# A change to a kernel

A Trainium2 kernel in raw Bass. Each change is traced through the code before it is run; then its result is given, and at the end why.

## The inputs

From the reference program:

~~~python
D_MODEL = 1024
BATCH = 1
SEQ = 2048
DEPTH = 1
DEC_BATCH = 8
DEC_SEQ = 4
PAST_LEN = 4096
PAGE_SIZE = 128
R_HEADS = 8
R_HEAD_DIM = 64
R_WIDTH = R_HEADS * R_HEAD_DIM
DECAY_RANK = 64
ICLR_RANK = 64
SHIFT_WIDTH = 3 * R_WIDTH + DECAY_RANK + ICLR_RANK
GN_EPS = 64e-5
A_HEADS = 8
A_KV_HEADS = 2
A_HEAD_DIM = 64
A_WIDTH = A_HEADS * A_HEAD_DIM
A_GROUP = A_HEADS // A_KV_HEADS
KV_WIDTH = A_KV_HEADS * A_HEAD_DIM
IDX_HEADS = 8
IDX_DIM = 32
TOPK_MAX = 256
Q_BLOCK = 128
PLE_DIM = 256
RMS_EPS = 1e-6
SPLITS = (SHIFT_WIDTH, R_WIDTH, A_WIDTH, KV_WIDTH, KV_WIDTH, IDX_HEADS * IDX_DIM, IDX_DIM, IDX_HEADS, A_WIDTH, D_MODEL, D_MODEL)
N_IN_COLS = SHIFT_WIDTH + R_WIDTH + 2 * A_WIDTH + 2 * KV_WIDTH + IDX_HEADS * IDX_DIM + IDX_DIM + IDX_HEADS + 2 * D_MODEL
kernel_name = "rwkv7_dsa_gated_hybrid_step"
_drawn_inputs = setup_inputs
def setup_inputs(seed: int = 0) -> dict:
    key = jax.random.key(seed)
    ks = jax.random.split(key, 32)
    f32 = jnp.float32
    nrm = lambda i, shape, scale: jax.random.normal(ks[i], shape, f32) * scale
    n_pages = PAST_LEN // PAGE_SIZE
    n_used = DEC_BATCH * n_pages
    n_phys = (n_used * 5) // 4
    perm = jax.random.permutation(ks[0], n_phys)
    page_table = perm[:n_used].reshape(DEC_BATCH, n_pages).astype(jnp.int32)
    return {
        'x_prompt': nrm(1, (BATCH, SEQ, D_MODEL), 1.0),
        'x_sample': nrm(2, (DEC_BATCH, DEC_SEQ, D_MODEL), 1.0),
        'p_prompt': nrm(3, (DEPTH, BATCH, SEQ, PLE_DIM), 1.0),
        'p_sample': nrm(4, (DEPTH, DEC_BATCH, DEC_SEQ, PLE_DIM), 1.0),
        'state_rwkv': nrm(5, (DEPTH, DEC_BATCH, R_HEADS, R_HEAD_DIM, R_HEAD_DIM), 0.5),
        'state_shift': nrm(6, (DEPTH, DEC_BATCH, SHIFT_WIDTH), 1.0),
        'cache_kv': nrm(7, (DEPTH, n_phys, PAGE_SIZE, 2, A_KV_HEADS, A_HEAD_DIM), 1.0),
        'cache_idx_k': nrm(8, (DEPTH, n_phys, PAGE_SIZE, IDX_DIM), 1.0),
        'page_table': page_table,
        'g_pre': 1.0 + nrm(9, (DEPTH, D_MODEL), 0.1),
        'w_in': nrm(10, (DEPTH, D_MODEL, N_IN_COLS), D_MODEL ** -0.5),
        'mu_shift': jax.random.uniform(ks[11], (DEPTH, SHIFT_WIDTH), f32),
        'w0': nrm(12, (DEPTH, R_WIDTH), 0.5),
        'w2': nrm(13, (DEPTH, DECAY_RANK, R_WIDTH), DECAY_RANK ** -0.5),
        'a0': nrm(14, (DEPTH, R_WIDTH), 0.1),
        'a2': nrm(15, (DEPTH, ICLR_RANK, R_WIDTH), ICLR_RANK ** -0.5),
        'k_k': 1.0 + nrm(16, (DEPTH, R_WIDTH), 0.1),
        'k_a': 1.0 + nrm(17, (DEPTH, R_WIDTH), 0.1),
        'r_k': nrm(18, (DEPTH, R_HEADS, R_HEAD_DIM), 0.1),
        'lnx_g': 1.0 + nrm(19, (DEPTH, R_WIDTH), 0.1),
        'lnx_b': nrm(20, (DEPTH, R_WIDTH), 0.01),
        'w_out_rwkv': nrm(21, (DEPTH, R_WIDTH, D_MODEL), R_WIDTH ** -0.5),
        'w_out_dsa': nrm(22, (DEPTH, A_WIDTH, D_MODEL), A_WIDTH ** -0.5),
        'w_out': nrm(23, (DEPTH, D_MODEL, D_MODEL), D_MODEL ** -0.5),
        'g_post': 1.0 + nrm(24, (DEPTH, D_MODEL), 0.1),
        'w_ple': nrm(25, (DEPTH, PLE_DIM, D_MODEL), PLE_DIM ** -0.5),
        'w_ple_gate': nrm(26, (DEPTH, D_MODEL, D_MODEL), D_MODEL ** -0.5),
    }
def setup_inputs(seed=0):
    import zlib
    import numpy as np
    out = dict(_drawn_inputs(seed))
    spreads = {}
    factors = {'k_k': 2.72, 'lnx_b': 8.0}
    for name, (base, spread) in spreads.items():
        noise = np.random.default_rng([zlib.crc32(name.encode()), seed]).standard_normal(out[name].shape)
        drawn = base * np.exp(spread * noise) if base else spread * noise
        out[name] = __import__('jax').numpy.asarray(drawn.astype(out[name].dtype))
    for name, factor in factors.items():
        out[name] = (out[name] * factor).astype(out[name].dtype)
    return out
~~~

## The kernel

This version passes the check below. Parts that the changes do not touch are left out, as marked.

~~~python
import concourse.bass as bass
import concourse.mybir as mybir
import numpy as np
from contextlib import ExitStack
F32 = mybir.dt.float32
BF16 = mybir.dt.bfloat16
I32 = mybir.dt.int32
U8 = mybir.dt.uint8
ALU = mybir.AluOpType
ACT = mybir.ActivationFunctionType
AX = mybir.AxisListType
D, T, PL = 1024, 2048, 256
SB, ST, PAST, PAGE = 8, 4, 4096, 128
NS = SB * ST
RH, HD, RW, SHIFT = 8, 64, 512, 1664
AH, KVH, G = 8, 2, 4
# ... lines 17 to 19 left out
P = 128
KD = D // P
NT = T // P
TG = T // 512
HT_W = T + NS
CG, CW = 5, HT_W // 5
# ... lines 26 to 48 left out
        self.eng, self.sem, self.n = eng, sem, 0
# ... lines 50 to 63 left out
class Stage:
# ... lines 65 to 69 left out
    def __exit__(self, *a):
        done = self.ctx.__exit__(*a)
# ... lines 72 to 74 left out
    def sb(self, name, shape, dt=F32):
        return self.ctx.enter_context(self.nc.sbuf_tensor(f"{self.name}_{name}", shape, dt))
    def ps(self, name, shape=(P, 512), dt=F32):
        return self.ctx.enter_context(self.nc.psum_tensor(f"{self.name}_{name}", list(shape), dt))
    def sem(self, name):
        self.used.append(self.nc.alloc_semaphore(f"{self.name}_{name}"))
# ... lines 81 to 90 left out
NA, NBB = len(A_BLOCKS), len(B_BLOCKS)
# ... lines 92 to 103 left out
    for _, _, width in index_units():
        for _ in range(2):
# ... lines 106 to 110 left out
def stage_front(nc, t, k, h_t, z_t, z_s, w_idx, w_idx_s, scores, part):
    NPG = PAST // PAGE
    NPH = t["cache_idx_k"].shape[1]
    with Stage(nc, "fro") as s:
# ... lines 115 to 138 left out
        wcol, sel = s.sb("wcol", [P, 2]), s.sb("sel", [P, 2, NS])
# ... lines 140 to 149 left out
        ssq_ok, rms_ok, rstd_ok, scaled, turned, put = (s.sem(n) for n in ("ssq_ok", "rms_ok", "rstd_ok", "scaled", "turned", "put"))
# ... lines 151 to 174 left out
        def load_w(eng, dst, j, sem):
            col, width = block_columns(j)
# ... lines 177 to 289 left out
        def _(pe):
# ... lines 291 to 307 left out
            for g in range(CG):
                pe.wait_ge(put, 2 * min(NT + 1, -(-CW * (g + 1) // P)))
                for i, j in enumerate(A_BLOCKS):
                    e, width = NA * g + i, block_columns(j)[1]
# ... lines 312 to 405 left out
        def _(act):
# ... lines 407 to 422 left out
            def evict(e, j, g):
                width = block_columns(j)[1]
# ... lines 425 to 487 left out
            total = CG * (NA + NBB)
            for i in range(3):
                act.wait_ge(stored[i], 16 * len(range(i, total, 3)))
        @block.vector
        def _(dve):
# ... lines 493 to 498 left out
            def invert(n):
                m = size(n)
                dve.wait_ge(rms_ok, n + 1)
                dve.reciprocal(rstd[0:m, n:n + 1], rms[0:m, n:n + 1]).then_inc(rstd_ok, 1)
            invert(0)
            for n in range(NT + 1):
# ... lines 505 to 507 left out
                dve.wait_ge(turned, n + 1)
# ... lines 509 to 539 left out
            for g in range(2):
                dve.tensor_scalar(sel[:, g, :], sel[:, g, :], wcol[:, g:g + 1], None, ALU.mult).then_inc(sel_ok, 1)
# ... lines 542 to 619 left out
            def mask(sc, n, th, left):
                chain.link(dve.tensor_scalar(tie[:, 0:n], sc, th, None, ALU.is_equal))
                chain.link(dve.tensor_tensor_scan(rank[:, 0:n], tie[:, 0:n], tie[:, 0:n], 0.0, ALU.add, ALU.max))
                chain.link(dve.scalar_tensor_tensor(tie[:, 0:n], rank[:, 0:n], left, tie[:, 0:n], ALU.is_le, ALU.mult))
                chain.link(dve.scalar_tensor_tensor(sc, sc, th, tie[:, 0:n], ALU.is_gt, ALU.add))
                chain.link(dve.tensor_scalar(sc, sc, -1.0, -LOW, ALU.add, ALU.mult))
# ... lines 626 to 646 left out
class RwkvFeatures:
# ... lines 648 to 696 left out
    def inverse_norm(self, dve, it):
        dve.wait_ge(self.f_sqrt, it + 1)
        dve.reciprocal(self.norm[:, :, :], self.norm[:, :, :]).then_inc(self.f_inv, 1)
# ... lines 700 to 718 left out
    def squash(self, act, it):
        act.wait_ge(self.f_xs, it + 1)
        act.activation(self.tza[0:64, :], self.xs[0:64, 12, :], ACT.Tanh).then_inc(self.f_tanh, 1)
        act.activation(self.tza[64:P, :], self.xs[64:P, 12, :], ACT.Copy).then_inc(self.f_tanh, 1)
# ... lines 723 to 752 left out
class GroupNorm:
    def __init__(self, s, k, m):
        self.k, self.m = k, m
        E = [P, 4, m]
        self.y, self.ysq, self.mean, self.gate, self.gth, self.bias = (
            s.sb("g_" + n, E) for n in ("y", "ysq", "mean", "gate", "gth", "bias"))
# ... lines 759 to 773 left out
    def half_tanh(self, act, it, zg):
        act.activation(self.gth[:, :, :], zg, ACT.Tanh, scale=0.5).then_inc(self.g_th, 1)
        act.wait_ge(self.g_th, it + 1)
        act.activation(self.gth[:, :, :], self.gth[:, :, :], ACT.Copy, scale=0.5).then_inc(self.g_half, 1)
# ... lines 778 to 783 left out
    def silu(self, dve, it, zg):
        dve.wait_ge(self.g_half, it + 1)
        dve.scalar_tensor_tensor(self.gate[:, :, :], self.gth[:, :, :], 0.5, zg, ALU.add, ALU.mult).then_inc(self.g_sil, 1)
# ... lines 787 to 791 left out
    def inverse(self, dve, it):
        dve.wait_ge(self.g_std, it + 1)
        dve.reciprocal(self.mean[:, :, :], self.mean[:, :, :]).then_inc(self.g_inv, 1)
    def add_bias(self, eng, it, bonus):
        eng.tensor_tensor(self.bias[:, :, :], bonus, self.par("lnx_b"), ALU.add).then_inc(self.g_bias, 1)
    def finish(self, eng, it, out):
        y = self.y[:, :, :]
        eng.wait_ge(self.g_inv, it + 1)
        eng.tensor_tensor(y, y, self.mean[:, :, :], ALU.mult).then_inc(self.g_n, 1)
        eng.wait_ge(self.g_n, it + 1)
        eng.tensor_tensor(y, y, self.par("lnx_g"), ALU.mult).then_inc(self.g_g, 1)
        eng.wait_ge(self.g_g, it + 1)
        eng.wait_ge(self.g_bias, it + 1)
        eng.tensor_tensor(y, y, self.bias[:, :, :], ALU.add).then_inc(self.g_b, 1)
        eng.wait_ge(self.g_b, it + 1)
        eng.wait_ge(self.g_sil, it + 1)
        eng.tensor_tensor(out, y, self.gate[:, :, :], ALU.mult).then_inc(self.g_out, 1)
# ... lines 809 to 812 left out
def stage_rwkv(nc, t, k, z_t, y_t):
    C = 32
    NC = P // C
    BLK = 2 * NC
    with Stage(nc, "rwk") as s:
        E = [P, 4, P]
# ... lines 819 to 825 left out
        zg = [s.sb(f"zg{i}", E) for i in range(2)]
# ... lines 827 to 832 left out
        kb, kbz = (s.sb(n, [P, 2, 4, P]) for n in ("kb", "kbz"))
# ... lines 834 to 850 left out
        y_2, g_th, gate, y_out = (s.sb(n, E) for n in ("y_2", "g_th", "gate", "y_out"))
# ... lines 852 to 856 left out
        x1_ok, pm_ok, mixed, tanhed, kr_ok, squared, k_summed, clamped = (
            s.sem(n) for n in ("x1_ok", "pm_ok", "mixed", "tanhed", "kr_ok", "squared", "k_summed", "clamped"))
# ... lines 859 to 878 left out
        h_w0, h_a0, h_ka, c_ka, _, h_b = (half[:, i, :] for i in range(6))
# ... lines 880 to 900 left out
        def _(sp):
            sp.dma_start(w2a2[0:64, :], t["w2"][0]).then_inc(loaded, 16)
            sp.dma_start(w2a2[64:P, :], t["a2"][0]).then_inc(loaded, 16)
            for m in range(NT + 4):
# ... lines 905 to 915 left out
                if e >= 0:
                    if e >= 2:
                        sp.wait_ge(gate_ok, e - 1)
                    sp.dma_start(zg[e % 2][:, :, :], g_rows[:, :, e * P + 1:e * P + 1 + P]).then_inc(zg_in[e % 2], 16)
# ... lines 920 to 928 left out
        def _(pool):
# ... lines 930 to 959 left out
            def receptance(m):
# ... lines 961 to 964 left out
                pool.tensor_tensor(rk[:, :, :], xs[m % 2][:, 0:4, :], kb[:, 0, :, :], ALU.mult).then_inc(rk_ok, 1)
# ... lines 966 to 979 left out
            def put_out(e):
# ... lines 981 to 984 left out
                pool.tensor_tensor(y_out[:, :, :], y_2[:, :, :], gate[:, :, :], ALU.mult).then_inc(y_out_ok, 1)
# ... lines 986 to 1015 left out
        def _(pe):
            def low_rank(m):
                pe.wait_ge(tanhed, m + 1)
# ... lines 1019 to 1085 left out
            def square(m, r):
# ... lines 1087 to 1094 left out
                for b in range(BLK):
                    for p in range(4):
                        w = rows(p)
                        if r == 0:
                            src, at = low[w, b, :], slice(64 * b, 64 * b + C)
                        elif r < 4:
                            src, at = ta[r % 2][w, b, :, :].rearrange("p i c -> p (i c)"), slice(64 * b, 64 * b + 64)
                        else:
                            src, at = ta[r % 2][w, b, 1, :], slice(64 * b + C, 64 * b + 64)
# ... lines 1104 to 1173 left out
            for n in ROUNDS:
                loop, inverse, features = there(n), there(n + 1), there(n + 2)
# ... lines 1176 to 1233 left out
        def _(act):
# ... lines 1235 to 1244 left out
            def squash(m):
# ... lines 1246 to 1248 left out
                act.activation(tza[:, :], xs[m % 2][0:64, 12, :], ACT.Tanh).then_inc(tanhed, 1)
# ... lines 1250 to 1295 left out
            def spread_norms(m):
# ... lines 1297 to 1299 left out
                act.activation(rnb[:, :, :], nrm[:, :, None].to_broadcast([P, 8, HD]), ACT.Copy).then_inc(rnb_ok, 1)
            def take_values(m):
# ... lines 1302 to 1304 left out
                act.activation(v_tok[m % 3][:, :, :], xx[:, 0, :].rearrange("p (c f) -> p c f", c=NC), ACT.Copy).then_inc(v_ok, 1)
            def take_keys(m):
# ... lines 1307 to 1309 left out
                act.activation(k_tok[m % 2][:, :, :], xx[:, 1, :].rearrange("p (c f) -> p c f", c=NC), ACT.Copy).then_inc(k_ok, 1)
            def take_rates(m):
                act.wait_ge(b_turned, m + 1)
                act.activation(b_tok[m % 2][:, :, :], xx[:, 1, :].rearrange("p (c f) -> p c f", c=NC), ACT.Copy, scale=-0.5).then_inc(b_ok, 1)
# ... lines 1314 to 1317 left out
            def take_bonus(m):
# ... lines 1319 to 1321 left out
                act.activation(flat(bs[:, :, :]), xx[:, 0, :], ACT.Copy, scale=0.5).then_inc(bs_ok, 1)
            def take_q(n, c):
                m = NC * n + c
                act.wait_ge(q_ok, m + 1)
                act.activation(q_tok[m % 2][:, :, :], qy[:, :, 0:64], ACT.Copy).then_inc(q_copied, 1)
            def take_y(n, c):
# ... lines 1328 to 1331 left out
                act.activation(y_tok[n % 2][:, c, :, :], qy[:, :, 128:192], ACT.Copy).then_inc(y_copied, 1)
# ... lines 1333 to 1340 left out
            def gate_tanh(e):
# ... lines 1342 to 1344 left out
                act.activation(g_th[:, :, :], zg[e % 2][:, :, :], ACT.Tanh, scale=0.5).then_inc(gth_ok, 1)
            act.wait_ge(set_up, 1)
            for n in ROUNDS:
                loop, inverse, features, inputs, norm = there(n), there(n + 1), there(n + 2), there(n + 3), there(n - 1)
# ... lines 1349 to 1403 left out
            act.activation(s_out[:, :, :], xx[0:HD, 0, :].rearrange("p (a c) -> p a c", a=4), ACT.Copy).then_inc(s_copied, 1)
        @block.vector
        def _(dve):
# ... lines 1407 to 1447 left out
            def invert(m):
                dve.wait_ge(rooted, m + 1)
                dve.reciprocal(nrm[:, :], nrm[:, :]).then_inc(inverted, 1)
            def unit_key(m):
# ... lines 1452 to 1460 left out
                dve.scalar_tensor_tensor(kb[:, 1, :, :], th_a[:, :, :], 1.0, kk[:, :, :], ALU.add, ALU.mult).then_inc(kka_ok, 1)
            def mixed_key(m):
# ... lines 1463 to 1465 left out
                dve.tensor_tensor(kb[:, 0, :, :], xs[m % 2][:, 4:8, :], mix[:, :, :], ALU.mult).then_inc(kx_ok, 1)
# ... lines 1467 to 1481 left out
            def mask(m):
                dve.wait_ge(grammed, m + 1)
                if m >= 2:
                    dve.wait_ge(y_ok, NC * (m - 1))
                for e in range(2):
                    dve.tensor_tensor(gram[m % 2][:, e, :, :, :, :].rearrange("p c i a t -> p c (i a t)"),
                                      zz[:, e, :].rearrange("p (c t) -> p c t", c=NC), mask4[:, None, :].to_broadcast([P, NC, P]), ALU.mult)\
                       .then_inc(masked, 1)
# ... lines 1490 to 1540 left out
            def invert_y(e):
                dve.wait_ge(dev_ok, e + 1)
                dve.reciprocal(y_var[:, :], y_var[:, :]).then_inc(idev_ok, 1)
# ... lines 1544 to 1555 left out
            def gate_y(e):
# ... lines 1557 to 1559 left out
                dve.scalar_tensor_tensor(gate[:, :, :], g_th[:, :, :], 1.0, zg[e % 2][:, :, :], ALU.add, ALU.mult).then_inc(gate_ok, 1)
            for n in ROUNDS:
                loop, inverse, features, inputs, norm = there(n), there(n + 1), there(n + 2), there(n + 3), there(n - 1)
# ... lines 1563 to 1622 left out
class MergeWeights:
    def __init__(self, nc, t, ctx):
        def sb(name, shape):
            return ctx.enter_context(nc.sbuf_tensor(name, shape, F32, side="right"))
# ... lines 1627 to 1631 left out
    def load(self, eng):
        for w, name in ((self.wr, "w_out_rwkv"), (self.wd, "w_out_dsa"), (self.wo, "w_out"), (self.wp, "w_ple"),
                        (self.wg, "w_ple_gate")):
            eng.dma_start(w[:, :, :], self.t[name][0].rearrange("(c p) d -> p c d", p=P)).then_inc(self.in_sbuf, 16)
        eng.dma_start(self.g_post[:, :], self.t["g_post"].to_broadcast([P, D])).then_inc(self.in_sbuf, 16)
def stage_merge(nc, t, k, z_t, z_s, y_t, y_s, weights):
    GROUPS = [(2 * g, 2 * g + 1) for g in range(7)] + [(14, NT), (15,)]
    SAMPLE = NT
    ORDER = [q for g in GROUPS for q in g]
    NG = len(GROUPS)
    W = 2 * P
    with Stage(nc, "mrg") as s:
# ... lines 1644 to 1650 left out
        sq, x2, th, y = s.sb("sq", [P, D], BF16), s.sb("x2", [P, D]), s.sb("th", [P, D]), s.sb("y", [P, D])
# ... lines 1652 to 1657 left out
        o_ok, sq_ok, rms_ok, inv_ok, half, n_ok, x2_ok = (s.sem(n) for n in ("o_ok", "sq_ok", "rms_ok", "inv_ok", "half", "n_ok", "x2_ok"))
# ... lines 1659 to 1675 left out
        def beside(i):
            for g, tiles in enumerate(GROUPS):
                if ORDER[i] in tiles and g + 1 < NG:
                    at, n = tiles.index(ORDER[i]), KD // len(tiles)
# ... lines 1680 to 1776 left out
        def _(act):
# ... lines 1778 to 1790 left out
            for i, tile in enumerate(ORDER):
# ... lines 1792 to 1804 left out
                act.activation(p_t[:, :, 0:n], pw[:, 0:2 * n].rearrange("p (c n) -> p c n", c=2), ACT.Copy).then_inc(p_c, 1)
# ... lines 1806 to 1808 left out
                act.activation(x_t[:, :, 0:n], pg[:, 0:KD * n].rearrange("p (c n) -> p c n", c=KD), ACT.Copy).then_inc(xt_c, 1)
# ... lines 1810 to 1814 left out
                act.activation(th[0:n, :], pg[0:n, :], ACT.Tanh, scale=0.5).then_inc(th_ok, 1)
        @block.vector
        def _(dve):
# ... lines 1818 to 1834 left out
            def give(i):
# ... lines 1836 to 1838 left out
                dve.scalar_tensor_tensor(th[0:n, :], th[0:n, :], 1.0, pw[0:n, :], ALU.add, ALU.mult).then_inc(s_ok, 1)
# ... lines 1840 to 1842 left out
                dve.scalar_tensor_tensor(y[0:n, :], th[0:n, :], 0.5, x2[0:n, :], ALU.mult, ALU.add).then_inc(out_ok, 1)
# ... lines 1844 to 1846 left out
            for i, tile in enumerate(ORDER):
# ... lines 1848 to 1852 left out
                dve.reciprocal(rstd[0:n, 1:2], rstd[0:n, 0:1]).then_inc(inv_ok, 1)
                dve.wait_ge(inv_ok, i + 1)
# ... lines 1855 to 1868 left out
def stage_rwkv_sample(nc, t, k, z_s, y_s, weights):
    with Stage(nc, "rws") as s:
        sc = nc.dram_tensor("rws_sc", [SB * RH, 6 * ST * HD], F32).ap()
# ... lines 1872 to 1875 left out
        before = s.sb("before", [SB, SHIFT])
        prev, cur = s.sb("prev", [P, 13, NS]), s.sb("cur", [P, 13, NS])
        zg = s.sb("zg", [P, 4, NS])
# ... lines 1879 to 1889 left out
        ld, st_in, ready, shifted, shift_c, turned, tok_ok, sc_ok, q_in, stepped, yt_ok, y_in, yturn, outs = (
            s.sem(n) for n in ("ld", "st_in", "ready", "shifted", "shift_c", "turned", "tok_ok", "sc_ok", "q_in", "stepped",
# ... lines 1892 to 1926 left out
        E = [P, 32, HD]
# ... lines 1928 to 1942 left out
        def _(pe):
# ... lines 1944 to 1955 left out
            for i, (n, p, src) in enumerate(quantities()):
                if i >= 4:
                    pe.wait_ge(tok_ok, i - 3)
                pe.transpose(pb[0:NS, 512 * (i % 4):512 * (i % 4) + P], src, k.ident[:, :]).then_inc(turned, 1)
# ... lines 1960 to 1966 left out
        def _(act):
# ... lines 1968 to 1971 left out
            for i, (n, p, _) in enumerate(quantities()):
                act.wait_ge(turned, i + 1)
# ... lines 1974 to 1981 left out
        def _(dve):
# ... lines 1983 to 1990 left out
            dve.tensor_copy(by_seq(zg[:, :, :]), z_s[:, Z_GR:Z_GR + 4, :, 1:5]).then_inc(packed, 1)
# ... lines 1992 to 2029 left out
def stage_sample_bias(nc, t, k, part, bias):
    QK = PAST // 4
    with Stage(nc, "sbi") as s:
# ... lines 2033 to 2036 left out
        def _(dve):
            chain = Chain(dve, step)
            at = [slice(NS * g, NS * g + NS) for g in range(4)]
# ... lines 2040 to 2051 left out
def stage_sample_attend(nc, t, k, z_s, bias, y_s):
    NPG = PAST // PAGE
    NPH = t["cache_kv"].shape[1]
    BUFS = 3
    GP = NPG // 4
    SHARE = (slice(0, 3), slice(3, 6), slice(6, 8))
    with Stage(nc, "sat") as s:
        table = s.sb("table", [1, SB * NPG], I32)
        kv = [s.sb(f"kv{i}", [P, NPG, 2 * P]) for i in range(BUFS)]
        kt = s.sb("kt", [P, NPG, P])
        qd, qf, sel = s.sb("qd", [P, SB, 4, NS]), s.sb("qf", [P, SB, ST, KVH, G]), s.sb("sel", [P, SB * ST, AH])
        v_new = s.sb("v_new", [ST, SB, P])
        prob, prob_n = [s.sb(f"prob{i}", [P, GP, 4, 32]) for i in range(2)], [s.sb(f"prob_n{i}", [P, ST]) for i in range(2)]
        pt, pt_n = s.sb("pt", [P, GP, P]), s.sb("pt_n", [ST, P])
# ... lines 2066 to 2070 left out
        zg, th, gate = s.sb("zg", [P, 4, NS]), s.sb("th", [P, 4, NS]), s.sb("gate", [P, 4, NS])
        ps, tp, po, end = s.ps("ps", [P, 4, 512]), s.ps("tp", [P, 1024]), s.ps("po"), s.ps("end")
        tab_in, vn_in, made, set_up, step = s.sem("tab_in"), s.sem("vn_in"), s.sem("made"), s.sem("set_up"), s.sem("step")
        kv_in = [[s.sems(f"kv_in{i}{g}", 3) for g in range(4)] for i in range(BUFS)]
        turned, biased, scored, peaked, exped, exp_n, flipped, flip_n, copied, weighed, kept = (
            s.sem(n) for n in ("turned", "biased", "scored", "peaked", "exped", "exp_n", "flipped", "flip_n", "copied", "weighed", "kept"))
        m_turned, peak_ok, spread, w_ok, all_w, joined, o_ok, o_turned, tanhed, gated = (
            s.sem(n) for n in ("m_turned", "peak_ok", "spread", "w_ok", "all_w", "joined", "o_ok", "o_turned", "tanhed", "gated"))
# ... lines 2079 to 2082 left out
        def load_pages(eng, b, who):
            i, mine = b % BUFS, SHARE[who]
            if b >= BUFS:
                eng.wait_ge(weighed, b - BUFS + 1)
                eng.wait_ge(turned, 4 * (b - BUFS) + 4)
            for g in range(4):
                at = [GP * g + a for a in range(mine.start, mine.stop)]
                pages = [eng.value_load(table[0:1, NPG * b + a:NPG * b + a + 1], min_val=0, max_val=NPH - 1) for a in at]
                for a, page in zip(at, pages):
                    eng.dma_start(kv[i][:, a:a + 1, :], kv_rows[bass.ds(page, 1), :, :].rearrange("o p c -> p o c"))\
# ... lines 2093 to 2107 left out
        def _(pe):
            def weigh(b):
                i = b % BUFS
                pe.wait_ge(exped, b + 1)
                pe.wait_ge(exp_n, b + 1)
                if b:
                    pe.wait_ge(kept, b)
                pe.transpose(po[0:ST, 256:256 + P], prob_n[b % 2][:, :], k.ident[:, :]).then_inc(flip_n, 1)
                for x in range(GP):
                    last = pe.transpose(tp[:, P * x:P * x + P], prob[b % 2][:, x, :, :].rearrange("p k i -> p (k i)"), k.ident[:, :])
                    if x % 4 == 3:
                        last.then_inc(flipped, 1)
                pe.wait_ge(copied, 3 * b + 3)
                for x in range(GP):
                    for g in range(4):
                        pe.matmul(po[rows(g), 0:P], pt[:, x, rows(g)], kv[i][:, GP * g + x, P:2 * P], start=(x == 0),
                                  stop=(x == GP - 1 and g < 3), skip_group_check=True)
                pe.matmul(po[rows(3), 0:P], pt_n[:, rows(3)], v_new[:, b, :], start=False, stop=True, skip_group_check=True)\
                  .then_inc(weighed, 1)
            pe.wait_ge(set_up, 1)
            pe.wait_ge(vn_in, 16)
            for b in range(SB):
# ... lines 2130 to 2132 left out
                for n in range(4):
                    for g in range(4):
                        last = pe.matmul(ps[rows(g), n, 0:257], sel[rows(g), ST * b:ST * b + ST, :].rearrange("p t h -> p (t h)"),
                                         bias[rows(g), n, :], start=True, stop=False, skip_group_check=True)
                last.then_inc(biased, 1)
                if b:
                    weigh(b - 1)
                pe.wait_ge(biased, b + 1)
                for g in range(4):
                    pe.wait_ge(turned, 4 * b + g + 1)
                    for f in range(4):
                        for n in range(4):
                            pe.matmul(ps[rows(g), n, 0:256], qd[rows(n), b, f, :], kt[rows(n), GP * g:GP * g + GP, 32 * f:32 * f + 32],
                                      start=False, stop=(f == 3), skip_group_check=True)
                for n in range(ST):
                    last = pe.matmul(ps[rows(3), n, 256:257], qf[:, b, :, :, :].rearrange("p t v g -> p (t v g)"), z_s[:, Z_K, b, 1 + n:2 + n],
                                     start=False, stop=True, skip_group_check=True)
                last.then_inc(scored, 1)
            weigh(SB - 1)
            pe.wait_ge(peaked, SB)
            pe.transpose(end[0:SB, 0:P], most[:, :], k.ident[:, :]).then_inc(m_turned, 1)
            pe.wait_ge(peak_ok, 2)
            pe.matmul(end[:, 256:256 + SB], peaks[:, :, :].rearrange("b g q -> b (g q)"), k.ident[0:SB, 0:SB], start=True, stop=True)\
              .then_inc(spread, 1)
# ... lines 2157 to 2162 left out
            for b in range(SB):
                last = pe.transpose(po[:, NS * b:NS * b + NS], o_2[:, b, :, :].rearrange("q e d -> q (e d)"), k.ident[0:NS, 0:NS])
            last.then_inc(o_turned, 1)
        @block.scalar
        def _(act):
# ... lines 2168 to 2171 left out
            act.activation(th[:, :, :], zg[:, :, :], ACT.Tanh, scale=0.5).then_inc(tanhed, 1)
            for b in range(SB):
                act.wait_ge(peaked, b + 1)
                act.activation(prob[b % 2][:, :, :, :].rearrange("p x k i -> p k x i"), ps[:, :, 0:256].rearrange("p k (x i) -> p k x i", i=32),
                               ACT.Exp, bias=less[:, b:b + 1], scale=float(HD ** -0.5), accum_out=sum_a[:, b:b + 1]).then_inc(exped, 1)
                act.activation(prob_n[b % 2][:, :], ps[:, :, 256:257].rearrange("p k o -> p (k o)"), ACT.Exp, bias=less[:, b:b + 1],
                               scale=float(HD ** -0.5), accum_out=sum_b[:, b:b + 1]).then_inc(exp_n, 1)
                act.wait_ge(flip_n, b + 1)
                if b:
                    act.wait_ge(weighed, b)
                act.activation(pt_n[:, :], po[0:ST, 256:256 + P], ACT.Copy).then_inc(copied, 1)
                for h in range(2):
                    act.wait_ge(flipped, 2 * b + h + 1)
                    act.activation(pt[:, 4 * h:4 * h + 4, :].rearrange("p x c -> p (x c)"), tp[:, 512 * h:512 * h + 512], ACT.Copy).then_inc(copied, 1)
# ... lines 2186 to 2190 left out
        def _(dve):
            chain = Chain(dve, step)
            chain.mark(dve.tensor_copy(zg[:, :, :].rearrange("p j (b c) -> p j b c", c=ST), z_s[:, Z_GA:Z_GA + 4, :, 1:5]))
            chain.mark(dve.memset(qf[:], 0.0))
            chain.mark(dve.memset(qd[:], 0.0))
            for g in range(4):
                one = k.ident[rows(g), rows(g)]
                chain.mark(dve.tensor_copy(sel[rows(g), :, :], one[:, :, None].to_broadcast([32, NS, AH])))
                chain.mark(dve.tensor_copy(same[rows(g), :], one))
            chain.catch_up()
            for h in range(AH):
                v_, e = h // G, h % 2
                chain.mark(dve.tensor_copy(qf[64 * v_:64 * v_ + 64, :, :, v_, h % G], z_s[64 * e:64 * e + 64, Z_Q + h // 2, :, 1:5]))
                for f in range(2):
                    chain.mark(dve.tensor_copy(qd[0:32, :, 2 * v_ + f, h::AH], z_s[64 * e + 32 * f:64 * e + 32 * f + 32, Z_Q + h // 2, :, 1:5]))
# ... lines 2206 to 2214 left out
            def keep(b):
                dve.wait_ge(weighed, b + 1)
                dve.tensor_copy(parts[:, b, :], po[:, 0:P]).then_inc(kept, 1)
            for b in range(SB):
                for g in range(4):
# ... lines 2220 to 2223 left out
                    dve.transpose(kt[:, GP * g:GP * g + GP, :], kv[b % BUFS][:, GP * g:GP * g + GP, 0:P]).then_inc(turned, 1)
# ... lines 2225 to 2227 left out
                chain.link(dve.tensor_reduce(most[:, b:b + 1], ps[:, :, 0:257], AX.XY, ALU.max))
# ... lines 2229 to 2234 left out
            dve.wait_ge(spread, 1)
# ... lines 2236 to 2243 left out
            dve.wait_ge(tanhed, 1)
            dve.scalar_tensor_tensor(gate[:, :, :], th[:, :, :], 1.0, zg[:, :, :], ALU.add, ALU.mult).then_inc(gated, 1)
            dve.wait_ge(joined, 1)
            dve.reciprocal(inv[:, :], end[0:NS, 0:SB]).then_inc(o_ok, 1)
# ... lines 2248 to 2256 left out
            dve.wait_ge(gated, 1)
            for e in range(2):
                w = slice(64 * e, 64 * e + 64)
                chain.link(dve.tensor_tensor(y_s[1][w, :, :].rearrange("p a (b c) -> p a b c", c=ST),
                                             po[w, 0:SB * NS].rearrange("p (b c a e) -> p a b c e", b=SB, c=ST, e=2)[:, :, :, :, e],
                                             gate[w, :, :].rearrange("p a (b c) -> p a b c", c=ST), ALU.mult))
def attend_plan():
    pairs = [(n // 4, n % 4) for n in range(4 * NT)]
    slices = []
    slice_no = {}
    for n, (b, _) in enumerate(pairs):
        for sl in range(b // 4 + 1):
            slice_no[n, sl] = len(slices)
            slices.append((n, sl, 512 if sl < b // 4 else P * (b % 4 + 1)))
    units = []
    first_unit, last_unit = {}, {}
    for n, (b, hh) in enumerate(pairs):
        mine = [("turn", n, u) for u in range((b + 2) // 2)]
        if hh == 3:
            mine.insert(1, ("flip", n, 0))
            mine.insert(min(3, len(mine)), ("spread", n, 0))
        first_unit[n] = len(units)
        units += mine
        last_unit[n] = len(units) - 1
    by_vector = []
    for kind, n, u in units:
        nu = (pairs[n][0] + 2) // 2
        by_vector.append(kind != "turn" or (n % 2 == 0 if nu == 1 else 5 * u < 2 * nu))
    return pairs, slices, slice_no, units, first_unit, last_unit, by_vector
def stage_attend(nc, t, k, z_t, scores, y_t):
    with Stage(nc, "att") as s:
        AHEAD = 2
# ... lines 2289 to 2294 stand in the diff
        qt = [s.sb(f"qt{i}", [P, 4, P]) for i in range(2)]
        zg = [s.sb(f"zg{i}", [P, 4, P]) for i in range(2)]
# ... lines 2297 to 2311 stand in the diff
        turned, weighed, copied_v, copied_a = (s.sem(n) for n in ("turned", "weighed", "copied_v", "copied_a"))
        inv_ok, tanhed, gated, y_done, stored = s.sem("inv_ok"), s.sem("tanhed"), s.sem("gated"), s.sem("y_done"), s.sems("stored", 2)
        sel_step, sel_ok = s.sem("sel_step"), s.sem("sel_ok")
        block = s.block()
        scale = float(HD ** -0.5)
        q_rows = z_t[Z_Q:Z_Q + 4].rearrange("j (e d) c -> d (j e) c", e=2)
        g_rows = z_t[Z_GA:Z_GA + 4].rearrange("j (e d) c -> d (j e) c", e=2)
        y_rows = y_t[1].rearrange("j (e d) c -> d (j e) c", e=2)
        def slices_at(n, pos):
            if n + AHEAD >= NP:
                return []
# ... lines 2323 to 2328 stand in the diff
        @block.sync
        def _(sp):
            sp.dma_start(kt[:, :], z_t[Z_K, :, 1:1 + T]).then_inc(kv_in, 16)
            sp.dma_start(v[:, :, :], t["kv_prompt"].rearrange("l b (n p) a h d -> p (l b n) a (h d)", p=P)[:, :, 1, :])\
              .then_inc(kv_in, 16)
            for b in range(NT):
                cols = slice(b * P + 1, b * P + 1 + P)
                if b >= 2:
                    sp.wait_ge(scored, slice_no[4 * (b - 2) + 3, (b - 2) // 4] + 1)
                for e in range(2):
                    sp.dma_start(qt[b % 2][64 * e:64 * e + 64, :, :], q_rows[:, 4 * e:4 * e + 4, cols]).then_inc(q_in[b % 2], 16)
                if b >= 2:
                    sp.wait_ge(gated, b - 1)
                for e in range(2):
                    sp.dma_start(zg[b % 2][64 * e:64 * e + 64, :, :], g_rows[:, 4 * e:4 * e + 4, cols]).then_inc(zg_in[b % 2], 16)
        @block.gpsimd
        def _(pool):
            chain = Chain(pool, sel_step)
            chain.link(pool.memset(sel[:, :, :], 0.0))
            view = sel[:, :, :].rearrange("p h (v d) -> p h v d", v=2)
            pool.affine_select(out=view, in_=view, compare_op=ALU.not_equal, fill=1.0, base=0,
                               pattern=[[-1, 4], [-4, 2], [0, 64]], channel_multiplier=1).then_inc(sel_ok, 1)
            for b in range(NT):
                cols = slice(b * P, b * P + P)
                pool.wait_ge(y_done, b + 1)
                for e in range(2):
                    pool.dma_start(y_rows[:, 4 * e:4 * e + 4, cols], y_out[b % 2][64 * e:64 * e + 64, :, :]).then_inc(stored[b % 2], 16)
            for i in range(2):
                pool.wait_ge(stored[i], 32 * (NT // 2))
        @block.tensor
        def _(pe):
            def score(n, sl):
                b, hh = pairs[n]
                z = slice_no[n, sl]
# ... lines 2363 to 2373 stand in the diff
                pe.wait_ge(copied_v if by_vector[i] else copied_a, copy_no[i])
            def turn(i):
                _, n, u = units[i]
                if u == 0:
# ... lines 2378 to 2394 stand in the diff
                b, hh = pairs[n]
                copied(i)
                if hh == 0 and u == 0 and b >= 2:
                    pe.wait_ge(y_done, b - 1)
# ... lines 2399 to 2416 stand in the diff
                        flip(i)
# ... lines 2418 to 2431 stand in the diff
        @block.scalar
        def _(act):
            def exp(n):
                b, hh = pairs[n]
                act.wait_ge(topped, n + 1)
                if hh == 0 and b >= 2:
                    act.wait_ge(inv_ok, b - 1)
                for e in range(2):
                    row = seen[n % 3][e][:, 0:P * (b + 1)]
                    act.activation(row, row, ACT.Exp, bias=shift[n % 3][:, e:e + 1], scale=scale,
                                   accum_out=total[b % 2][:, 4 * e + hh:4 * e + hh + 1]).then_inc(expd, 1)
            exp(0)
            for n in range(NP):
                b, hh = pairs[n]
                if n + 1 < NP:
                    exp(n + 1)
                if hh == 0:
                    act.wait_ge(zg_in[b % 2], 32 * (b // 2) + 32)
                    if b:
                        act.wait_ge(gated, b)
                    act.activation(th[:, :], zg[b % 2][:, :, :].rearrange("p a c -> p (a c)"), ACT.Tanh, scale=0.5).then_inc(tanhed, 1)
                for i in range(first_unit[n], last_unit[n] + 1):
# ... lines 2454 to 2460 stand in the diff
                b, _ = pairs[n]
                z = slice_no[n, sl]
                width = slices[z][2]
                dve.wait_ge(scored, z + 1)
                if sl == 0 and n >= 3:
# ... lines 2466 to 2472 stand in the diff
                    return
                dve.wait_ge(s_read, 2 * z + 2)
# ... lines 2475 to 2516 stand in the diff
    z_t = nc.dram_tensor("z_t", [NB, P, T + 1], F32).ap()
    y_t = nc.dram_tensor("y_t", [2, 4, P, T], F32).ap()
    with ExitStack() as ctx:
        k = Constants()
        def const(name, shape, dt=F32):
            return ctx.enter_context(nc.sbuf_tensor(name, shape, dt))
        k.ident, k.identb, k.heads = const("ident", [P, P]), const("identb", [P, P], BF16), const("heads", [P, P])
        k.causal = const("causal", [P, 896], BF16)
        k.m_lt, k.m_le, k.m_gt = const("m_lt", [P, P]), const("m_le", [P, P]), const("m_gt", [P, P])
        k.s_lt, k.s_le, k.s_gt = const("s_lt", [P, P]), const("s_le", [P, P]), const("s_gt", [P, P])
        k.chunk_start = const("chunk_start", [P, 512])
        k.eps, k.gn_eps = const("eps", [P, 1]), const("gn_eps", [P, 1])
        k.param, k.one_ka = const("param", [P, NPAR]), const("one_ka", [P, 4])
        w_idx, w_idx_s = const("w_idx", [P, NT * IH]), const("w_idx_s", [NS, IH])
        z_s = const("z_s", [P, NB, SB, ST + 1])
        y_s = const("y_s0", [P, 4, NS]), const("y_s1", [P, 4, NS])
        model, wide = ExitStack(), ExitStack()
        h_t = model.enter_context(nc.sbuf_tensor("h_t", [P, KD, HT_W], F32, side="right"))
        part = wide.enter_context(nc.sbuf_tensor("part", [P, LQ], F32))
        scores = wide.enter_context(nc.sbuf_tensor("scores", [P, SCORE_W], F32))
# ... lines 2537 to 2554 left out
def kernel(**inputs):
# ... lines 2556 to 2561 left out
    for name in INS:
        a = np.ascontiguousarray(inputs[name])
        arrays[f"in_{name}"] = a
        t[name] = nc.dram_tensor(f"in_{name}", a.shape, mb.dt.from_np(a.dtype), kind="ExternalInput").ap()
    for name, shape in OUTS:
        t[name] = nc.dram_tensor(f"out_{name}", shape, mb.dt.from_np(np.dtype("float32")), kind="ExternalOutput").ap()
# ... lines 2568 to 2570 left out
~~~

## The check

Each version is built for the chip and then run in the instruction-level simulator with its race detector on. The run must end, and the outputs must be finite and agree with the reference within bounds. A version can fail by a data race, a semaphore race, a deadlock, NaN or inf, wrong values, a read of memory that it has not written, or a refusal by the build. The simulator fills memory that was never written with NaN and refuses most reads of bytes that still belong to an earlier tile. The race detector takes semaphore waits and drains, with what follows from them, as order. Queue order serves between TensorE's matmuls and transposes, except in the row-tile case below; on another engine it does not order a compute instruction's write after an earlier compute instruction's read, whatever the distance. It also counts as data races, when nothing orders them, two engines on one PSUM bank and 32-partition quadrant, reads included; two matmuls from different row tiles of one tiling mode into one bank and quadrant; and two Pool instructions in which different Q7 cores both read or both write the same 16 partitions, the cores being counted from each operand's start partition. A wait on an engine's compute instruction covers its earlier compute instructions. Most reads of SBUF or PSUM bytes last written under another tensor's name are refused, padding included.

## Change 1, to the kernel above

~~~diff
--- before.py
+++ after.py
@@ -2289,6 +2289,14 @@
         pairs, slices, slice_no, units, first_unit, last_unit, by_vector = attend_plan()
         NP = len(pairs)
         copy_no = [sum(1 for w in by_vector[:i + 1] if w == by_vector[i]) for i in range(len(units))]
+        groups = [[0]]
+        for i in range(1, len(units)):
+            flipped = units[i][0] == "spread" and any(units[j][0] == "flip" for j in groups[-1])
+            if len(groups[-1]) < 4 and units[i][1] - units[groups[-1][0]][1] <= 1 and not flipped:
+                groups[-1].append(i)
+            else:
+                groups.append([i])
+        group_no = {i: j for j, group in enumerate(groups) for i in group}
         turn_no = [sum(1 for x in units[:i + 1] if x[0] == "turn") for i in range(len(units))]
         kt = s.sb("kt", [P, T])
         v = s.sb("v", [P, NT, P])
@@ -2297,15 +2305,15 @@
         th, gate, gate2 = s.sb("th", [P, 4 * P]), s.sb("gate", [P, 4 * P]), s.sb("gate2", [P, 4 * P])
         y_out = [s.sb(f"y_out{i}", [P, 4, P]) for i in range(2)]
         seen = [[s.sb(f"seen{i}{e}", [P, T]) for e in range(2)] for i in range(3)]
-        prob_t = [s.sb(f"prob_t{i}", [P, 512]) for i in range(4)]
+        prob_t = [s.sb(f"prob_t{i}", [P, 512]) for i in range(8)]
         top = [s.sb(f"top{i}", [P, 2, TG]) for i in range(3)]
         most = [s.sb(f"most{i}", [P, 2]) for i in range(3)]
         shift = [s.sb(f"shift{i}", [P, 2]) for i in range(3)]
         total = [s.sb(f"total{i}", [P, AH]) for i in range(2)]
         inverse, inv_t = s.sb("inverse", [P, AH]), s.sb("inv_t", [AH, P])
         sel = s.sb("sel", [AH, 4, P])
-        ps = [[s.ps(f"ps{i}{e}") for e in range(2)] for i in range(2)]
-        pt = [s.ps(f"pt{i}") for i in range(2)]
+        ps = [s.ps(f"ps{e}") for e in range(2)]
+        pt = [s.ps(f"pt{i}") for i in range(4)]
         po = [s.ps(f"po{i}") for i in range(2)]
         kv_in, q_in, zg_in = s.sem("kv_in"), s.sems("q_in", 2), s.sems("zg_in", 2)
         scored, s_read, reduced, topped, expd = (s.sem(n) for n in ("scored", "s_read", "reduced", "topped", "expd"))
@@ -2323,6 +2331,8 @@
             m = last_unit[n] - first_unit[n] + 1
             count = pairs[n + AHEAD][0] // 4 + 1
             return [sl for sl in range(count) if sl * m // count == pos]
+        def slices_beside(group):
+            return [(units[i][1] + AHEAD, sl) for i in group for sl in slices_at(units[i][1], i - first_unit[units[i][1]])]
         def blocks_of(n, u):
             b = pairs[n][0]
             return [kb for kb in (2 * u, 2 * u + 1) if kb <= b]
@@ -2363,11 +2373,11 @@
                 width = slices[z][2]
                 if sl == 0 and hh == 0:
                     pe.wait_ge(q_in[b % 2], 32 * (b // 2) + 32)
-                if z >= 2:
-                    pe.wait_ge(s_read, 2 * (z - 1))
+                if z:
+                    pe.wait_ge(s_read, 2 * z)
                 for e in range(2):
                     w = slice(64 * e, 64 * e + 64)
-                    last = pe.matmul(ps[z % 2][e][:, 0:width], qt[b % 2][w, hh, :], kt[w, 512 * sl:512 * sl + width],
+                    last = pe.matmul(ps[e][:, 0:width], qt[b % 2][w, hh, :], kt[w, 512 * sl:512 * sl + width],
                                      start=True, stop=True)
                 last.then_inc(scored, 1)
             def copied(i):
@@ -2378,17 +2388,17 @@
                     pe.wait_ge(expd, 2 * n + 2)
                 for e in range(2):
                     for a, kb in enumerate(blocks_of(n, u)):
-                        last = pe.transpose(pt[i % 2][:, 256 * e + P * a:256 * e + P * a + P], seen[n % 3][e][:, P * kb:P * kb + P],
+                        last = pe.transpose(pt[i % 4][:, 256 * e + P * a:256 * e + P * a + P], seen[n % 3][e][:, P * kb:P * kb + P],
                                             k.ident[:, :])
                 last.then_inc(turned, 1)
             def flip(i):
                 _, n, _ = units[i]
                 pe.wait_ge(inv_ok, n // 4 + 1)
-                pe.transpose(pt[i % 2][0:AH, 0:P], inverse[:, :], k.ident[:, :]).then_inc(turned, 1)
+                pe.transpose(pt[i % 4][0:AH, 0:P], inverse[:, :], k.ident[:, :]).then_inc(turned, 1)
             def spread(i, flipped):
                 copied(flipped)
                 for hh in range(4):
-                    last = pe.matmul(pt[i % 2][:, P * hh:P * hh + P], sel[:, hh, :], inv_t[:, :], start=True, stop=True)
+                    last = pe.matmul(pt[i % 4][:, P * hh:P * hh + P], sel[:, hh, :], inv_t[:, :], start=True, stop=True)
                 last.then_inc(turned, 1)
             def weigh(i):
                 _, n, u = units[i]
@@ -2399,18 +2409,18 @@
                 for a, kb in enumerate(blocks_of(n, u)):
                     for e in range(2):
                         last = pe.matmul(po[b % 2][64 * e:64 * e + 64, P * hh:P * hh + P], v[:, kb, 64 * e:64 * e + 64],
-                                         prob_t[i % 4][:, 256 * e + P * a:256 * e + P * a + P], start=(kb == 0), stop=(kb == b))
+                                         prob_t[i % 8][:, 256 * e + P * a:256 * e + P * a + P], start=(kb == 0), stop=(kb == b))
                 last.then_inc(weighed, 1)
             pe.wait_ge(kv_in, 32)
             pe.wait_ge(sel_ok, 1)
             for n in range(AHEAD):
                 score(n, 0)
             flipped = 0
-            for n in range(NP):
-                for i in range(first_unit[n], last_unit[n] + 1):
+            for j, group in enumerate(groups):
+                for i in group:
                     kind = units[i][0]
-                    if i >= 2:
-                        copied(i - 2)
+                    if i >= 4:
+                        copied(i - 4)
                     if kind == "turn":
                         turn(i)
                     elif kind == "flip":
@@ -2418,14 +2428,20 @@
                         flipped = i
                     else:
                         spread(i, flipped)
-                    for sl in slices_at(n, i - first_unit[n]):
-                        score(n + AHEAD, sl)
-                    if i and units[i - 1][0] == "turn":
-                        weigh(i - 1)
-            weigh(len(units) - 1) if units[-1][0] == "turn" else None
+                slices_left = slices_beside(group)
+                to_weigh = [i for i in groups[j - 1] if units[i][0] == "turn"] if j else []
+                while slices_left or to_weigh:
+                    if slices_left:
+                        score(*slices_left.pop(0))
+                    for _ in range(2):
+                        if to_weigh:
+                            weigh(to_weigh.pop(0))
+            for i in groups[-1]:
+                if units[i][0] == "turn":
+                    weigh(i)
         def room_in_prob_t(eng, i):
-            if i >= 4 and units[i - 4][0] == "turn":
-                eng.wait_ge(weighed, turn_no[i - 4])
+            if i >= 8 and units[i - 8][0] == "turn":
+                eng.wait_ge(weighed, turn_no[i - 8])
         def halves(ap, i):
             _, n, u = units[i]
             return ap.rearrange("p (e c) -> p e c", e=2)[:, :, 0:P * len(blocks_of(n, u))]
@@ -2454,7 +2470,7 @@
                     if not by_vector[i]:
                         act.wait_ge(turned, i + 1)
                         room_in_prob_t(act, i)
-                        act.activation(halves(prob_t[i % 4][:, :], i), halves(pt[i % 2][:, :], i), ACT.Copy).then_inc(copied_a, 1)
+                        act.activation(halves(prob_t[i % 8][:, :], i), halves(pt[i % 4][:, :], i), ACT.Copy).then_inc(copied_a, 1)
         @block.vector
         def _(dve):
             def mask(n, sl):
@@ -2466,7 +2482,7 @@
                     dve.wait_ge(turned, last_unit[n - 3] + 1)
                 c = score_slice(b) + 512 * sl
                 for e in range(2):
-                    dve.tensor_tensor_reduce(seen[n % 3][e][:, 512 * sl:512 * sl + width], ps[z % 2][e][:, 0:width],
+                    dve.tensor_tensor_reduce(seen[n % 3][e][:, 512 * sl:512 * sl + width], ps[e][:, 0:width],
                                              scores[:, c:c + width], 1.0, -3.4e38, ALU.add, ALU.max,
                                              accum_out=top[n % 3][:, e, sl:sl + 1]).then_inc(s_read, 1)
                 if sl < b // 4:
@@ -2475,42 +2491,58 @@
                 dve.tensor_reduce(most[n % 3][:, :], top[n % 3][:, :, 0:sl + 1], AX.X, ALU.max).then_inc(reduced, 1)
                 dve.wait_ge(reduced, n + 1)
                 dve.tensor_scalar(shift[n % 3][:, :], most[n % 3][:, :], -scale, None, ALU.mult).then_inc(topped, 1)
+            def spread_of(b):
+                return max(copy_no[i] for i in range(first_unit[4 * b + 3], last_unit[4 * b + 3] + 1) if units[i][0] == "spread")
             def finish(b):
                 dve.wait_ge(weighed, turn_no[last_unit[4 * b + 3]])
-                dve.wait_ge(copied_v, max(copy_no[i] for i in range(first_unit[4 * b + 3], last_unit[4 * b + 3] + 1)
-                                          if units[i][0] == "spread"))
+                dve.wait_ge(copied_v, spread_of(b))
                 if b >= 2:
                     dve.wait_ge(stored[b % 2], 32 * (b // 2))
                 dve.scalar_tensor_tensor(y_out[b % 2][:, :, :].rearrange("p a c -> p (a c)"), po[b % 2][:, :], 0.5, gate2[:, :],
                                          ALU.mult, ALU.mult).then_inc(y_done, 1)
+            def copy(i):
+                _, n, _ = units[i]
+                b, hh = pairs[n]
+                if i == first_unit[n]:
+                    if hh == 3:
+                        dve.wait_ge(expd, 2 * n + 2)
+                        dve.reciprocal(inverse[:, :], total[b % 2][:, :]).then_inc(inv_ok, 1)
+                    if hh == 1:
+                        dve.wait_ge(tanhed, b + 1)
+                        if b:
+                            dve.wait_ge(copied_v, spread_of(b - 1))
+                        dve.scalar_tensor_tensor(gate[:, :], th[:, :], 1.0, zg[b % 2][:, :, :].rearrange("p a c -> p (a c)"),
+                                                 ALU.add, ALU.mult).then_inc(gated, 1)
+                kind = units[i][0]
+                if by_vector[i]:
+                    dve.wait_ge(turned, i + 1)
+                if kind == "flip":
+                    dve.tensor_copy(inv_t[:, :], pt[i % 4][0:AH, 0:P]).then_inc(copied_v, 1)
+                elif kind == "spread":
+                    dve.wait_ge(gated, b + 1)
+                    dve.tensor_tensor(gate2[:, :], pt[i % 4][:, :], gate[:, :], ALU.mult).then_inc(copied_v, 1)
+                elif by_vector[i]:
+                    room_in_prob_t(dve, i)
+                    dve.tensor_copy(halves(prob_t[i % 8][:, :], i), halves(pt[i % 4][:, :], i)).then_inc(copied_v, 1)
             for n in range(AHEAD):
                 mask(n, 0)
-            for n in range(NP):
-                b, hh = pairs[n]
-                if hh == 3:
-                    dve.wait_ge(expd, 2 * n + 2)
-                    dve.reciprocal(inverse[:, :], total[b % 2][:, :]).then_inc(inv_ok, 1)
-                if hh == 1:
-                    dve.wait_ge(tanhed, b + 1)
-                    dve.scalar_tensor_tensor(gate[:, :], th[:, :], 1.0, zg[b % 2][:, :, :].rearrange("p a c -> p (a c)"),
-                                             ALU.add, ALU.mult).then_inc(gated, 1)
-                for i in range(first_unit[n], last_unit[n] + 1):
-                    kind = units[i][0]
-                    if by_vector[i]:
-                        dve.wait_ge(turned, i + 1)
-                    if kind == "flip":
-                        dve.tensor_copy(inv_t[:, :], pt[i % 2][0:AH, 0:P]).then_inc(copied_v, 1)
-                    elif kind == "spread":
-                        dve.wait_ge(gated, b + 1)
-                        dve.tensor_tensor(gate2[:, :], pt[i % 2][:, :], gate[:, :], ALU.mult).then_inc(copied_v, 1)
-                    elif by_vector[i]:
-                        room_in_prob_t(dve, i)
-                        dve.tensor_copy(halves(prob_t[i % 4][:, :], i), halves(pt[i % 2][:, :], i)).then_inc(copied_v, 1)
-                    for sl in slices_at(n, i - first_unit[n]):
-                        mask(n + AHEAD, sl)
-                    if i == first_unit[n] and hh == 0 and b:
-                        finish(b - 1)
-            finish(NT - 1)
+            done = 0
+            for j, group in enumerate(groups):
+                beside = slices_beside(group)
+                for i in group[0:2]:
+                    copy(i)
+                for at in beside[0:1]:
+                    mask(*at)
+                for i in group[2:]:
+                    copy(i)
+                for at in beside[1:]:
+                    mask(*at)
+                while done < NT - 1 and group_no[last_unit[4 * done + 3]] + 1 <= j:
+                    finish(done)
+                    done += 1
+            while done < NT:
+                finish(done)
+                done += 1
 class Constants:
     pass
 def build(nc, t):
~~~

### Trace

1. Hunks in order.
 - `groups`, `group_no`: units are cut into runs of at most four, spanning pairs that differ by at most 1. A `spread` may not join a group that holds its `flip`.
 - `prob_t`: 4 slots become 8. `ps`: 2x2 banks become 2. `pt`: 2 banks become 4.
 - `slices_beside(group)`: collects the score slices attached to a group's units.
 - `score`: single slot, `s_read` wait of `2 * z`.
 - `turn`, `flip`, `spread`, `weigh`: indices `i % 4` and `i % 8`.
 - PE main loop: all units of a group, then scores interleaved with the previous group's weighs.
 - `room_in_prob_t`: distance 8. ACT copy: new indices. `mask`: `ps[e]`.
 - DVE: `spread_of`, `copy(i)` (holds the reciprocal, the gate and the copies), an extra `copied_v` wait before `gate`, and a new loop `group[0:2]`, `beside[0:1]`, `group[2:]`, `beside[1:]`, `finish`.

2. PSUM. Each `s.ps` is [P, 512] fp32, which is 2 KiB, one bank. Before: 4 + 2 + 2 = 8. After: 2 + 4 + 2 = 8, and the Trainium skill's PSUM page gives 8 banks per partition. It fits. `prob_t` grows by 4 x 2 KiB = 8 KiB per partition. The total with the omitted allocations cannot be formed, so no finding rests on it.

3. Does the single `ps` slot race? `score` z waits `s_read` at 2z. Each mask raises `s_read` twice, so 2z means masks 0 to z-1 are done, both halves. `mask` z waits `scored` at z+1. For z = 0 there is no wait and no earlier reader. Slices are numbered by pair and then by `sl`, and `slices_beside` walks units in that order, so z rises by one on both engines. Closed.

4. Does `pt[i % 4]` get overwritten early? Before unit i, `copied(i - 4)` waits the copy counter of the engine that drained unit i-4. Unit 4 waits for unit 0, unit 8 for unit 4. `flip` and `spread` are counted under `by_vector`, since `kind != "turn"` makes the flag true. Closed.

5. Does `prob_t[i % 8]` get overwritten early? `room_in_prob_t` waits `turn_no[i - 8]`. Groups have at most four units, so i-8 lies before group j-1 and is weighed in PE group j-1 or earlier. If i-8 is not a turn, the last reader of the slot is the weigh of i-16 or before. PE issues it before unit i's turn, and the copy waits `turned` at i+1, which covers it. Closed, for race and for cycle.

6. Can a turn wait for a mask not yet reached? `turn` at u == 0 waits `expd` at 2n+2, so all masks of pair n must be done. They stand beside units of pair n-2. A group that contains pair n starts at pair n-1 or later, so those units are in an earlier group on both PE and DVE. The `<= 1` test closes that.

7. `gate` gets `dve.wait_ge(copied_v, spread_of(b - 1))` before its rewrite. That spread copy is earlier on DVE itself, so the wait is reachable and orders the rewrite after the read. `finish(b)` runs in the group after its last unit, while PE weighs that unit; PE has no need of that `y_done` until block b+2. Closed.

8. Does `spread` meet its `flip` copy? `spread` calls `copied(flipped)`, and the grouping puts it in a later group than the flip. DVE's flip copy is then in an earlier DVE group. Closed.

9. `flip` itself waits on DVE: `pe.wait_ge(inv_ok, n // 4 + 1)`. The increment is in `copy(i)` when `i == first_unit[n]` and `hh == 3`. Flip is inserted at index 1, so it directly follows the first unit and may share its group. Question: can DVE be held before that `copy` by something PE does only after the flip? The DVE order puts `mask(*beside[0])` between `group[0:2]` and `group[2:]`, and PE issues the group's scores after the whole group. The danger is a group with the first unit at position 2, the flip at position 3, and a non-empty `beside`.

10. Groups by hand. Turns per pair are (b+2)//2.
 - Block 0: units 0 to 5 (turns of n = 0, 1, 2, 3, then flip 4, spread 5). Groups [0,1], [2,3,4], and 5 starts a new group. First unit of pair 3 is unit 3, position 1: safe.
 - Block 1: units 6 to 11. Groups [5,6], [7,8], [9,10]. First unit 9, position 0: safe.
 - Block 2: n=8: 12,13; n=9: 14,15; n=10: 16,17; n=11: 18 turn, 19 flip, 20 turn, 21 spread. Groups [11,12,13], [14..17], [18,19,20]. Safe.
 - Block 3: n=12: 22,23; n=13: 24,25; n=14: 26,27; n=15: 28 turn, 29 flip, 30 turn, 31 spread. Groups [21,22,23], [24..27], [28,29,30]. Safe.
 - Block 4, three turns per pair: n=16: 32..34; n=17: 35..37; n=18: 38..40; n=19: 41 turn, 42 flip, 43 turn, 44 spread, 45 turn. Groups [31,32,33,34], [35,36,37,38], [39,40,41,42]. The last one spans pairs 18 and 19, a difference of 1, and holds four units. First unit 41 is at position 2 and flip 42 at position 3.

11. Is `beside` non-empty there? Unit 39 is position 1 of pair 18. `slices_at(18, 1)`: pair 20 is in block 5, count 5//4 + 1 = 2, m = 3; slice 0 gives 0, slice 1 gives 1*3//2 = 1. So (20, 1) is attached to unit 39. Unit 41, position 0 of pair 19, has m = 5 and attaches (21, 0). Thus `beside` = [(20,1), (21,0)].

12. The two queues at that group.
 - PE: turns 39, 40, 41, then `flip(42)` waits `inv_ok` at 19//4 + 1 = 5. Scores (20,1) and (21,0) are issued only after that.
 - DVE: `copy(39)`, `copy(40)`, then `mask(20, 1)` waits `scored` at its own number plus 1, which only PE's `score(20, 1)` supplies. `copy(41)`, with the reciprocal that raises `inv_ok` from 4 to 5, stands after it.
 Neither wait can be met. The reciprocal sits outside the `by_vector` test, and no other printed line raises `inv_ok`. Before the change the reciprocal stood at the head of pair n's DVE iteration and each unit's scores followed that unit, so the cycle did not exist.

13. ACT offers no escape: it raises neither `inv_ok` nor `scored`. Its copies of units up to 41 depend on `turned` and `weighed`, already reachable. The stop depends on no timing, as both orders are program orders of single queues.

14. Weighing. The buffer reuse in steps 3 to 7 closes, so no earlier race was found. Blocks 0 to 3 run through; in block 4, group [39,40,41,42] leaves PE waiting on `inv_ok` and DVE waiting on `scored` on every schedule. The forecast is a deadlock between the tensor and vector queues.

Verdict before the run: it deadlocks (chance of passing: 3 in 100).

### Result

The version deadlocked.

~~~text
DeadlockException: Deadlock detected!
simulate(): machine quiescent with 49 timeline(s) still parked — deadlock:
  core 0 I-11112: parked on SemWait { wait: SyncWait { sync_type: semaphore, id: 105, ant_name: Some("att_scored"), wait_mode: sem_ge_imm, wait_value: Some(32), wait_reg: None }, receive_overhead_ns: 0 }
  core 0 I-11185: parked on SemWait { wait: SyncWait { sync_type: semaphore, id: 117, ant_name: Some("att_y_done"), wait_mode: sem_ge_imm, wait_value: Some(5), wait_reg: None }, receive_overhead_ns: 8 }
  core 0 I-11628: parked on SemWait { wait: SyncWait { sync_type: semaphore, id: 114, ant_name: Some("att_inv_ok"), wait_mode: sem_ge_imm, wait_value: Some(5), wait_reg: None }, receive_overhead_ns: 29 }
[cut]
~~~

## Trying a fix

Step 12 found it. `att_inv_ok` 5 is the wait of `flip(42)`; 32 on `att_scored` is sync's `qt` wait for block 7, and `att_y_done` 5 is Pool's for block 4. Vector's wait, `scored` at 26, falls in the cut part. The reciprocal must precede the group's first `mask`.

~~~diff
--- before.py
+++ after.py
@@ -2501,11 +2501,14 @@
                 dve.scalar_tensor_tensor(y_out[b % 2][:, :, :].rearrange("p a c -> p (a c)"), po[b % 2][:, :], 0.5, gate2[:, :],
                                          ALU.mult, ALU.mult).then_inc(y_done, 1)
+            def invert(i):
+                _, n, _ = units[i]
+                b, hh = pairs[n]
+                if i == first_unit[n] and hh == 3:
+                    dve.wait_ge(expd, 2 * n + 2)
+                    dve.reciprocal(inverse[:, :], total[b % 2][:, :]).then_inc(inv_ok, 1)
             def copy(i):
                 _, n, _ = units[i]
                 b, hh = pairs[n]
                 if i == first_unit[n]:
-                    if hh == 3:
-                        dve.wait_ge(expd, 2 * n + 2)
-                        dve.reciprocal(inverse[:, :], total[b % 2][:, :]).then_inc(inv_ok, 1)
                     if hh == 1:
                         dve.wait_ge(tanhed, b + 1)
@@ -2530,4 +2533,6 @@
             for j, group in enumerate(groups):
                 beside = slices_beside(group)
+                for i in group:
+                    invert(i)
                 for i in group[0:2]:
                     copy(i)
~~~

`invert` now runs before every copy and mask of its group. Its `expd` wait needs masks beside pair n-2 and the scalar copies of that pair, all from earlier groups because a group spans at most two pairs. The previous block's `flip` was awaited long before `inverse` is rewritten. No memory or semaphore is added. The remaining risk is a fault in blocks 4 to 15, which never finished; the group order shows none. Chance of passing: 88 in 100.

The patched version passed the check.

The pass confirms that the reciprocal, moved ahead of its group's copies and masks, cures the deadlock; the patched version was not run on a chip. The change's groups, buffers and order of masks stay. Given up: in a group such as [39, 40, 41, 42], `copy(39)` now stands behind the `expd` wait of pair 19; `copy(40)` issues nothing on the vector queue, since `by_vector` is false for unit 40. The gate's wait in `copy` needs no such move: no PE instruction waits on `gated` itself, and the scalar and sync queues wait on a block's `gated` only in a later block.

## Why change 1 failed

The rule comes from the code: two in-order queues stop for good when each waits on what the other issues later. In the original kernel the reciprocal stood at the head of pair n's DVE iteration, and each unit's scores followed that unit, which protected these lines. The Trainium skill's page on debugging hangs names unsatisfiable semaphore waits as a cause, so a chip would likely stop too (not run).

The trace in hindsight. Steps 9 to 12 decided it, and they hold: recounting gives the same group and `beside`, with the flip's wait at 5 and slice 25 behind it. Step 2 leaves the SBUF total open; the patched version keeps the same buffers and passed, which settles it for the build. The same pass supports steps 3 to 8, whose single `ps` slot, four `pt` banks and eight `prob_t` slots are unchanged there.

To carry over. When units are batched and scores or masks move to a batch's end on one queue but its middle on another, walk the batches by hand and check that each wait inside a batch is raised before the other queue's first wait on work issued after it. Include batches that straddle a pair boundary, since the first four blocks here were safe.
